# A change to a kernel

A Trainium2 kernel in Tile. Each change is traced through the code before it is run; then its result is given, and at the end why.

## The inputs

From the reference program:

~~~python
D_MODEL = 1024
BATCH = 1
SEQ = 256
DEPTH = 1
SSM_GROUP = 16
N_SSM_GROUPS = 32
SSM_WIDTH = SSM_GROUP * N_SSM_GROUPS
SSM_STATE = 64
DT_MIN = 0.001
DT_MAX = 0.1
N_HEADS = 8
HEAD_DIM = 64
ATTN_WIDTH = N_HEADS * HEAD_DIM
MOBA_BLOCK = 256
MOBA_TOPK = 3
Q_CHUNK = 128
ROPE_THETA = 10000.0
D_FF = 2816
RMS_EPS = 1e-6
NEG_INF = -1e30
IN_WIDTH = SSM_WIDTH + 3 * ATTN_WIDTH + 2 * D_MODEL
kernel_name = "hybrid_s5_moba_macaron_block"
_drawn_inputs = setup_inputs
def setup_inputs(seed: int = 0) -> dict:
    key = jax.random.key(seed)
    ks = iter(jax.random.split(key, 40))
    def nrm(shape, scale):
        return jax.random.normal(next(ks), shape, jnp.float32) * scale
    def gain(shape):
        return 1.0 + nrm(shape, 0.01)
    G, P, Hg = N_SSM_GROUPS, SSM_STATE, SSM_GROUP
    a_im_base = jnp.pi * jnp.arange(P, dtype=jnp.float32)
    return {
        "x": nrm((BATCH, SEQ, D_MODEL), 1.0),
        "ffn1_norm": gain((DEPTH, D_MODEL)),
        "ffn1_w_gate": nrm((DEPTH, D_MODEL, D_FF), D_MODEL ** -0.5),
        "ffn1_w_up": nrm((DEPTH, D_MODEL, D_FF), D_MODEL ** -0.5),
        "ffn1_w_down": nrm((DEPTH, D_FF, D_MODEL), D_FF ** -0.5),
        "mix_norm": gain((DEPTH, D_MODEL)),
        "w_in": nrm((DEPTH, D_MODEL, IN_WIDTH), D_MODEL ** -0.5),
        "ssm_a_re": -0.5 + nrm((DEPTH, G, P), 0.01),
        "ssm_a_im": a_im_base + nrm((DEPTH, G, P), 0.01),
        "ssm_b_re": nrm((DEPTH, G, P, Hg), (2.0 * Hg) ** -0.5),
        "ssm_b_im": nrm((DEPTH, G, P, Hg), (2.0 * Hg) ** -0.5),
        "ssm_c_re": nrm((DEPTH, G, Hg, P), (2.0 * P) ** -0.5),
        "ssm_c_im": nrm((DEPTH, G, Hg, P), (2.0 * P) ** -0.5),
        "ssm_d": nrm((DEPTH, SSM_WIDTH), 1.0),
        "ssm_log_dt": jax.random.uniform(next(ks), (DEPTH, G), jnp.float32, math.log(DT_MIN), math.log(DT_MAX)),
        "glu_w": nrm((DEPTH, SSM_WIDTH, SSM_WIDTH), SSM_WIDTH ** -0.5),
        "glu_b": nrm((DEPTH, SSM_WIDTH), 0.01),
        "w_branch_ssm": nrm((DEPTH, SSM_WIDTH, D_MODEL), SSM_WIDTH ** -0.5),
        "w_branch_attn": nrm((DEPTH, ATTN_WIDTH, D_MODEL), ATTN_WIDTH ** -0.5),
        "w_out": nrm((DEPTH, D_MODEL, D_MODEL), D_MODEL ** -0.5),
        "ffn2_norm": gain((DEPTH, D_MODEL)),
        "ffn2_w_gate": nrm((DEPTH, D_MODEL, D_FF), D_MODEL ** -0.5),
        "ffn2_w_up": nrm((DEPTH, D_MODEL, D_FF), D_MODEL ** -0.5),
        "ffn2_w_down": nrm((DEPTH, D_FF, D_MODEL), D_FF ** -0.5),
        "final_norm": gain((D_MODEL,)),
    }
def setup_inputs(seed=0):
    import zlib
    import numpy as np
    out = dict(_drawn_inputs(seed))
    spreads = {}
    factors = {'ffn1_norm': 8.0,
     'mix_norm': 8.0,
     'ssm_a_re': 64.0,
     'ssm_a_im': 41.36,
     'ssm_b_re': 60.816,
     'ssm_b_im': 59.384,
     'ssm_c_re': 59.76,
     'ssm_c_im': 59.6,
     'ssm_log_dt': 43.208,
     'glu_b': 200.0,
     'ffn2_norm': 199.436,
     'final_norm': 184.773}
    for name, (base, spread) in spreads.items():
        noise = np.random.default_rng([zlib.crc32(name.encode()), seed]).standard_normal(out[name].shape)
        drawn = base * np.exp(spread * noise) if base else spread * noise
        out[name] = __import__('jax').numpy.asarray(drawn.astype(out[name].dtype))
    for name, factor in factors.items():
        out[name] = (out[name] * factor).astype(out[name].dtype)
    return out
~~~

## The kernel

This version passes the check below.

~~~python
import math
from contextlib import ExitStack
import numpy as np
import concourse.bass as bass
import concourse.tile as tile
from concourse import mybir
from concourse._compat import with_exitstack
F32 = mybir.dt.float32
F32R = mybir.dt.float32r
I32 = mybir.dt.int32
AF = mybir.ActivationFunctionType
ALU = mybir.AluOpType
AX = mybir.AxisListType
PSUM = bass.MemoryType.PSUM
T = 256
D = 1024
KD = D // 128
FF = 2816
KF = FF // 128
SW = 512
NH = 8
HD = 64
NGP = 16
NC = 64
UT = 8
RB = 5
FH1, FH2 = 2, 1
RMS_EPS = 1e-6
NEG = -1e30
MAGIC = 12582912.0
TWO_PI = 2.0 * math.pi
C1 = 6.28125
C2 = math.floor((TWO_PI - C1) * 2.0 ** 18) / 2.0 ** 18
C3 = TWO_PI - C1 - C2
PI_LO = 3.1415925
TURN = 6.283185
EXP_C = [1.9875691500e-4, 1.3981999507e-3, 8.3334519073e-3, 4.1665795894e-2, 1.6666665459e-1, 5.0000001201e-1, 1.0]
RSQRT_MAGIC = float(0x5F1FFFF9)
RSQRT_A = 0.703952253
RSQRT_B = 2.38924456
_COLS = {}
_off = 0
for _n, _w in (("ident", 128), ("mask", 128), ("cos", T), ("sin", T), ("chunk", NC), ("eye32", 32),
               ("glub", 4), ("d", 4), ("are", NGP), ("aim", NGP), ("ldt", NGP)):
    _COLS[_n] = (_off, _off + _w)
    _off += _w
CONST_W = _off
@with_exitstack
def hybrid_layer(ctx: ExitStack, tc: tile.TileContext, xT, wst, consts, bc, out):
    nc = tc.nc
    V, S, G, PE = nc.vector, nc.scalar, nc.gpsimd, nc.tensor
    NU = wst.shape[0]
    cp = ctx.enter_context(tc.tile_pool(name="cp", bufs=1))
    ring = ctx.enter_context(tc.tile_pool(name="ring", bufs=RB))
    stg = ctx.enter_context(tc.tile_pool(name="stg", bufs=4))
    ev = ctx.enter_context(tc.tile_pool(name="ev", bufs=2))
    ps_m = ctx.enter_context(tc.tile_pool(name="ps_m", bufs=3, space=PSUM))
    ps_s = ctx.enter_context(tc.tile_pool(name="ps_s", bufs=2, space=PSUM))
    ps_a = ctx.enter_context(tc.tile_pool(name="ps_a", bufs=3, space=PSUM))
    ctx.enter_context(tc.manual_schedule())
    def tt(out, a, b, op=ALU.mult, eng=None):
        (eng or V).tensor_tensor(out=out, in0=a, in1=b, op=op)
    def ts(out, a, s1, op0, s2=None, op1=None, eng=None):
        if op1 is None:
            (eng or V).tensor_scalar(out=out, in0=a, scalar1=s1, scalar2=None, op0=op0)
        else:
            (eng or V).tensor_scalar(out=out, in0=a, scalar1=s1, scalar2=s2, op0=op0, op1=op1)
    def stt(out, a, s, b, op0, op1):
        V.scalar_tensor_tensor(out=out, in0=a, scalar=s, in1=b, op0=op0, op1=op1)
    def act(out, a, func=AF.Copy, **kw):
        S.activation(out=out, in_=a, func=func, **kw)
    xg = cp.tile([128, 4 * KD + KD * T], F32, name="xg")
    gn = xg[:, 0:4 * KD].rearrange("p (a k) -> p a k", a=4)
    x = xg[:, 4 * KD:].rearrange("p (k t) -> p k t", k=KD)
    cst = cp.tile([128, CONST_W], F32, name="cst")
    def const(n):
        return cst[:, _COLS[n][0]:_COLS[n][1]]
    ident = const("ident")
    ones = cp.tile([128, 128], F32, name="ones")
    V.memset(ones, 1.0)
    warm = cp.tile([128, 1], F32, name="warm")
    act(warm, ones[:, 0:1], AF.Silu)
    halfpi = cp.tile([128, 1], F32, name="halfpi")
    V.memset(halfpi, math.pi / 2)
    inv = cp.tile([128, T], F32, name="inv")
    inv_tm = cp.tile([128, 2], F32, name="inv_tm")
    nrm = cp.tile([128, 2, 2], F32, name="nrm")
    acc = cp.tile([128, T], F32, name="acc")
    staged, split = {}, {}
    state = {"load": 0, "hi": 0, "lo": 0, "back": 0, "at": -1}
    LA = RB - 1
    def cuts(n):
        return [0, 256, 512, 1024] if n == 0 else [0, 512, 1024] if n == 1 else [0, 1024]
    def load(n, i):
        if i == 0:
            staged[n] = stg.tile([128, UT * 128], F32, name="stage", tag="stage")
        c = slice(*cuts(n)[i:i + 2])
        nc.sync.dma_start(out=staged[n][:, c], in_=wst[n, :, c])
    def hi(n, i):
        if i == 0:
            split[n] = [ring.tile([128, UT * 128], F32R, name="wh", tag="wh"), None]
            split.pop(n - RB, None)
        c = slice(*cuts(n)[i:i + 2])
        act(split[n][0][:, c], staged[n][:, c])
    def lo(n, i):
        if i == 0:
            split[n][1] = ring.tile([128, UT * 128], F32R, name="wl", tag="wl")
        c = slice(*cuts(n)[i:i + 2])
        tt(split[n][1][:, c], staged[n][:, c], split[n][0][:, c], ALU.subtract)
    def load_to(u):
        while state["load"] <= min(u, NU - 1):
            load(state["load"], 0)
            state["load"] += 1
    def split_hi(u):
        while state["hi"] <= min(u, NU - 1):
            load_to(state["hi"])
            hi(state["hi"], 0)
            state["hi"] += 1
    def split_lo(u):
        while state["lo"] <= min(u, NU - 1):
            split_hi(state["lo"])
            lo(state["lo"], 0)
            staged.pop(state["lo"])
            state["lo"] += 1
    deferred = []
    hooks = {}
    def weight(n, cnt=1):
        u, s = divmod(n, UT)
        if u > state["at"]:
            state["at"] = u
            split_hi(u + LA - state["back"])
            split_lo(u + LA - 1 - state["back"])
            load_to(u + LA + 2)
            while deferred:
                deferred.pop(0)()
            if u in hooks:
                hooks.pop(u)()
        h, lo = split[u]
        return h[:, s * 128:(s + cnt) * 128], lo[:, s * 128:(s + cnt) * 128]
    pos = [0]
    def mm3(ps, n, xh, xl, start, stop):
        wh, wl = weight(n)
        PE.matmul(ps, wh, xh, start=start, stop=False)
        PE.matmul(ps, wh, xl, start=False, stop=False)
        PE.matmul(ps, wl, xh, start=False, stop=stop)
    def gemm(xh, xl, nk, ps=None):
        if ps is None:
            ps = ps_m.tile([128, T], F32, name="mm", tag="mm")
        for k in range(nk):
            mm3(ps, pos[0] + k, xh[:, k, :], xl[:, k, :], k == 0, k == nk - 1)
        pos[0] += nk
        return ps
    xh = cp.tile([128, KD, T], F32R, name="xh")
    xl = cp.tile([128, KD, T], F32R, name="xl")
    def split_x(k, g):
        act(xh[:, k, :], x[:, k, :], scale=gn[:, g, k:k + 1])
        stt(xl[:, k, :], x[:, k, :], gn[:, g, k:k + 1], xh[:, k, :], ALU.mult, ALU.subtract)
    def square(k, first, last=False):
        dst = acc if first else ev.tile([128, T], F32, name="sq", tag="sq")
        act(dst, x[:, k, :], AF.Square)
        if not first:
            tt(acc, acc, dst, ALU.add, eng=V if last else G)
    def norm(extra=None):
        pss = [ps_a.tile([128, 1], F32, name="nps", tag="at") for _ in range(2)]
        terms = [acc] if extra is None else [acc, extra]
        for n, a in enumerate(terms):
            for i in range(2):
                for o in (0, 64):
                    PE.matmul(pss[i][o:o + 64, :], a[:, i * 128 + o:i * 128 + o + 64], ones[:, 0:1],
                              start=n == 0, stop=n == len(terms) - 1)
        v, t, y = nrm[:, 0, :], nrm[:, 1, :], inv_tm
        for i in range(2):
            ts(v[:, i:i + 1], pss[i], 1.0 / D, ALU.mult, RMS_EPS, ALU.add)
        ts(y.bitcast(I32), v.bitcast(I32), -0.5, ALU.mult, RSQRT_MAGIC, ALU.add)
        tt(t, y, y)
        tt(t, t, v)
        stt(y, t, RSQRT_B, y, ALU.subtract, ALU.mult)
        tt(t, y, y)
        stt(t, t, RSQRT_A * RSQRT_A, v, ALU.mult, ALU.mult)
        ts(v, t, -0.375 * RSQRT_A, ALU.mult, 1.25 * RSQRT_A, ALU.add)
        tt(v, v, t)
        stt(y, v, 1.875 * RSQRT_A, y, ALU.subtract, ALU.mult)
    def spread(copy=True):
        dg = ev.tile([128, 2, 128], F32, name="dg", tag="sq")
        ps = ps_a.tile([128, T], F32, name="ips", tag="at")
        for i in range(2):
            ts(dg[:, i, :], ident, inv_tm[:, i:i + 1], ALU.mult)
        PE.matmul(ps, ones, dg.rearrange("p a b -> p (a b)"), start=True, stop=True)
        act(inv, ps)
        return ps
    def psum(i):
        if i % 2:
            return ps_a.tile([128, T], F32, name="mma", tag="at")
        return ps_m.tile([128, T], F32, name="mm", tag="mm")
    def ffn(pool, bg, parts, norm_at, done):
        kh = KF // parts
        for f in range(parts):
            ah = pool.tile([128, kh, T], F32R, name="ah", tag="ah")
            al = pool.tile([128, kh, T], F32R, name="al", tag="al")
            def finish(j, gs, up):
                tt(gs, gs, up)
                act(ah[:, j, :], gs)
                deferred.append(lambda o=al[:, j, :], a=gs, b=ah[:, j, :]: tt(o, a, b, ALU.subtract))
            def gated(gp):
                gs = ev.tile([128, T], F32, name="gs", tag="gs")
                tt(gs, gp, inv)
                act(gs, gs, AF.Silu)
                return gs
            for j in range(kh):
                if f == 0 and j < 2:
                    if j == 0:
                        first = [psum(i) for i in range(4)]
                        for k in range(KD):
                            for i in range(4):
                                mm3(first[i], pos[0], xh[:, k, :], xl[:, k, :], k == 0, k == KD - 1)
                                pos[0] += 1
                            if k == norm_at:
                                norm()
                        if norm_at is None:
                            norm()
                        spread()
                    gs = gated(first[2 * j])
                    finish(j, gs, first[2 * j + 1])
                else:
                    gs = gated(gemm(xh, xl, KD, psum(0)))
                    finish(j, gs, gemm(xh, xl, KD, psum(1)))
                bg(1.5)
            for m in range(KD):
                ps = gemm(ah, al, kh)
                t = ev.tile([128, T], F32, name="dn", tag="sg")
                stt(t, ps, 0.5, inv, ALU.mult, ALU.mult)
                tt(x[:, m, :], t, x[:, m, :], ALU.add)
                if f == parts - 1:
                    done(m)
                bg(0.8)
    def s5_build(pool, tab):
        bct = pool.tile([128, 4, NGP, 32], F32, name="bct")
        def fetch():
            nc.sync.dma_start(out=cst, in_=consts)
            nc.sync.dma_start(out=bct, in_=bc.rearrange("p (a g n) -> p a g n", a=4, g=NGP))
        hooks[2] = fetch
        br, bi, cr, ci = (bct[:, i] for i in range(4))
        sm = pool.tile([128, 48, NGP], F32, name="sm")
        ki = pool.tile([128, NGP], I32, name="ki")
        names = {}
        def s(n):
            if n not in names:
                names[n] = len(names)
            return sm[:, names[n], :]
        def pts(out, a, s1, op0, s2=None, op1=None):
            ts(out, a, s1, op0, s2, op1, eng=G)
        def ptt(out, a, b, op=ALU.mult):
            tt(out, a, b, op, eng=G)
        def pstt(out, a, s1, b, op0, op1):
            pts(s("tmp"), a, s1, op0)
            ptt(out, s("tmp"), b, op1)
        def exp(dst, src):
            a, b, r, p = s("ea"), s("eb"), s("er"), s("ep")
            pts(a, src, 88.0, ALU.min, -87.0, ALU.max)
            pts(b, a, 1.0 / math.log(2.0), ALU.mult, MAGIC, ALU.add)
            pts(b, b, MAGIC, ALU.subtract)
            pstt(r, b, -0.693359375, a, ALU.mult, ALU.add)
            pstt(r, b, 2.12194440e-4, r, ALU.mult, ALU.add)
            pts(p, r, EXP_C[0], ALU.mult)
            for c in EXP_C[1:]:
                pstt(p, p, c, r, ALU.add, ALU.mult)
            pts(p, p, 1.0, ALU.add)
            pts(ki, b, 127.0, ALU.add, 8388608.0, ALU.mult)
            ptt(dst, p, ki.bitcast(F32))
        def reduce(dst, src, t):
            pts(t, src, 1.0 / TWO_PI, ALU.mult, MAGIC, ALU.add)
            pts(t, t, MAGIC, ALU.subtract)
            pstt(dst, t, -C1, src, ALU.mult, ALU.add)
            pstt(dst, t, -C2, dst, ALU.mult, ALU.add)
            pstt(dst, t, -C3, dst, ALU.mult, ALU.add)
        yield 0.0
        are, aim = const("are"), const("aim")
        dt, y, t = s("dt"), s("y"), s("t")
        exp(dt, const("ldt"))
        ptt(t, aim, dt)
        reduce(y, t, s("k"))
        phi = s("phi")
        pts(t, y, 4.0, ALU.mult)
        reduce(phi, t, s("k"))
        pts(y, y, PI_LO, ALU.min, -PI_LO, ALU.max)
        u, uh, ul = s("u"), s("uh"), s("ul")
        pts(u, phi, 1.0 / TWO_PI, ALU.mult)
        pts(uh, u, 48.0, ALU.add)
        pts(uh, uh, 48.0, ALU.subtract)
        ptt(ul, u, uh, ALU.subtract)
        yk = s("yk")
        ptt(t, are, dt)
        mag = s("mag")
        exp(mag, t)
        den = s("den")
        ptt(den, are, are)
        ptt(t, aim, aim)
        ptt(den, den, t, ALU.add)
        sn, cs = s("sn"), s("cs")
        yield 8.0
        act(yk, y, AF.Abs)
        act(sn, y, AF.Sin)
        act(cs, yk, AF.Sin, scale=-1.0, bias=halfpi)
        m2, m4 = s("m2"), s("m4")
        ptt(m2, mag, mag)
        ptt(m4, m2, m2)
        pr, pi = {}, {}
        for d in range(1, 5):
            pr[d], pi[d] = s(f"pr{d}"), s(f"pi{d}")
        ptt(pr[1], mag, cs)
        ptt(pi[1], mag, sn)
        def cmul(o, a, b):
            ptt(s("q1"), pr[a], pr[b])
            ptt(s("q2"), pi[a], pi[b])
            ptt(s("q3"), pr[a], pi[b])
            ptt(s("q4"), pi[a], pr[b])
            ptt(pr[o], s("q1"), s("q2"), ALU.subtract)
            ptt(pi[o], s("q3"), s("q4"), ALU.add)
        nr, fr, fi = s("nr"), s("fr"), s("fi")
        V.reciprocal(out=den, in_=den)
        pts(nr, pr[1], -1.0, ALU.add)
        ptt(s("q1"), nr, are)
        ptt(s("q2"), pi[1], aim)
        ptt(s("q3"), pi[1], are)
        ptt(s("q4"), nr, aim)
        ptt(s("q1"), s("q1"), s("q2"), ALU.add)
        ptt(s("q3"), s("q3"), s("q4"), ALU.subtract)
        ptt(fr, s("q1"), den)
        ptt(fi, s("q3"), den)
        cmul(2, 1, 1)
        cmul(3, 2, 1)
        cmul(4, 2, 2)
        npr, npi = {}, {}
        for d in range(1, 5):
            npr[d], npi[d] = s(f"npr{d}"), s(f"npi{d}")
            pts(npr[d], pr[d], -1.0, ALU.mult)
            pts(npi[d], pi[d], -1.0, ALU.mult)
        shape = [128, NGP, NC]
        t1 = pool.tile(shape, F32, name="t1", tag="t1")
        t2 = pool.tile(shape, F32, name="t2", tag="t2")
        ch = const("chunk")[:, None, :].to_broadcast(shape)
        C = tab.tile(shape, F32, name="rotc", tag="rotc")
        Sn = tab.tile(shape, F32, name="rots", tag="rots")
        tt(C, uh[:, :, None].to_broadcast(shape), ch)
        yield 1.2
        tt(Sn, ul[:, :, None].to_broadcast(shape), ch)
        yield 1.2
        tt(t1, C, Sn, ALU.add)
        yield 1.2
        ts(t1, t1, MAGIC, ALU.add, MAGIC, ALU.subtract)
        yield 0.7
        tt(t1, C, t1, ALU.subtract)
        yield 1.2
        tt(t1, t1, Sn, ALU.add)
        yield 1.2
        act(t2, t1, AF.Abs)
        act(Sn, t1, AF.Sin, scale=TURN)
        act(C, t2, AF.Sin, scale=-TURN, bias=halfpi)
        M4 = tab.tile(shape, F32, name="m4t", tag="m4t")
        G.tensor_copy(M4, m4[:, :, None].to_broadcast(shape))
        G.memset(M4[:, :, 0:1], 0.0)
        yield 0.1
        w = [128, NGP, 32]
        q1 = pool.tile(w, F32, name="q1", tag="t1")
        q2 = pool.tile(w, F32, name="q2", tag="t2")
        def bcast(a):
            return a[:, :, None].to_broadcast(w)
        def cpair(dst, ar, ai, br_, bi_, op):
            n = ar.shape[1]
            a1, a2 = q1[:, :n], q2[:, :n]
            tt(a1, ar, br_)
            tt(a2, ai, bi_)
            tt(dst, a1, a2, op)
        bbr = pool.tile(w, F32, name="bbr")
        bbi = pool.tile(w, F32, name="bbi")
        cpair(bbr, br, bi, bcast(fr), bcast(fi), ALU.subtract)
        yield 1.9
        cpair(bbi, bi, br, bcast(fr), bcast(fi), ALU.add)
        yield 1.9
        Rt = [tab.tile([128, NGP, 128], F32, name=f"rt{i}", tag=f"rt{i}") for i in range(2)]
        Rp = pool.tile([128, 8, 4, 32], F32, name="rp")
        CA = [tab.tile([128, NGP, 5, 32], F32, name=f"ca{i}") for i in range(2)]
        Tt = tab.tile([128, NGP, 4, 32], F32, name="tt")
        G.memset(Tt, 0.0)
        def fill_r(part, half):
            sl = slice(8 * half, 8 * half + 8)
            w8 = [128, 8, 32]
            def b8(a):
                return a[:, sl, None].to_broadcast(w8)
            for e in range(4):
                o = Rp[:, :, 3 - e, :]
                if e == 0:
                    act(o, (bbr, bbi)[part][:, sl])
                elif part == 0:
                    cpair(o, bbr[:, sl], bbi[:, sl], b8(pr[e]), b8(pi[e]), ALU.subtract)
                else:
                    cpair(o, bbr[:, sl], bbi[:, sl], b8(pi[e]), b8(pr[e]), ALU.add)
                yield 1.0 if e else 0.1
        def turn_r(part, half):
            for b in range(2):
                ps = ps_s.tile([128, 4, 128], F32, name="rps", tag="s5")
                for i in range(4):
                    PE.transpose(ps[:, i, :], Rp[:, 4 * b + i].rearrange("p a b -> p (a b)"), ident)
                g0 = 8 * half + 4 * b
                act(Rt[part][:, g0:g0 + 4, :], ps)
                yield 0.3
        g1 = pool.tile(w, F32, name="g1")
        g2 = pool.tile(w, F32, name="g2")
        def fill_c(part):
            for e in range(5):
                o = CA[part][:, :, e, :]
                if e == 0:
                    ts(o, (cr, ci)[part], 1.0 if part == 0 else -1.0, ALU.mult, eng=G)
                    continue
                ptt(g1, cr, bcast((pr, npi)[part][e]))
                ptt(g2, ci, bcast((pi, npr)[part][e]))
                ptt(o, g1, g2, (ALU.subtract, ALU.add)[part])
        fill_c(0)
        fill_c(1)
        for part in range(2):
            for half in range(2):
                yield from fill_r(part, half)
                yield 2.0
                yield from turn_r(part, half)
        kps = ps_s.tile([128, 4, 128], F32, name="kps", tag="s5")
        for j in range(4):
            for part in range(2):
                for q in range(4):
                    PE.matmul(kps[32 * q:32 * q + 32, j, :], (bbr, bbi)[part][:, 4 * j + q, :],
                              CA[part][:, 4 * j + q, 0:4, :].rearrange("p a b -> p (a b)"),
                              start=part == 0, stop=part == 1)
        yield 1.9
        ed = pool.tile([128, 4, 32], F32, name="ed")
        tt(ed, const("eye32")[:, None, :].to_broadcast([128, 4, 32]),
           const("d")[:, :, None].to_broadcast([128, 4, 32]))
        tt(kps[:, :, 0:32], kps[:, :, 0:32], ed, ALU.add)
        yield 1.9
        Tv = Tt.rearrange("p (j q) t n -> p j q (t n)", q=4)
        for q in range(4):
            for sh in range(4):
                act(Tv[32 * sh:32 * sh + 32, :, q, 32 * sh:128], kps[32 * q:32 * q + 32, :, 0:128 - 32 * sh])
            yield 0.5
        tab_out.update(C=C, S=Sn, M4=M4, Rt=Rt, CA=CA, T=Tt)
    tab_out = {}
    def mixer(pool, tab):
        C, Sn, M4, Rt, CA, Tt = (tab_out[n] for n in ("C", "S", "M4", "Rt", "CA", "T"))
        def token_major(name, side):
            acc2 = [ps_m.tile([128, 512], F32, name=name, tag="mm") for _ in range(2)]
            for k in range(KD):
                wh, wl = weight(pos[0], 4)
                for i in range(2):
                    sl = slice(i * 128, (i + 1) * 128)
                    PE.matmul(acc2[i], xh[:, k, sl], wh, start=k == 0, stop=False)
                    PE.matmul(acc2[i], xh[:, k, sl], wl, start=False, stop=False)
                    PE.matmul(acc2[i], xl[:, k, sl], wh, start=False, stop=k == KD - 1)
                pos[0] += 4
                if k in side:
                    side[k]()
            return acc2
        up = token_major("up", {2: norm})
        spread()
        cosi, sini = const("cos"), const("sin")
        U = pool.tile([128, NGP, 2, 32], F32, name="U")
        for i in range(2):
            us = pool.tile([128, 512], F32, name="us5", tag="us5", bufs=2)
            act(us, up[i], scale=inv_tm[:, i:i + 1])
            V.transpose(out=U[:, :, i, :], in_=us.rearrange("p (g n) -> p g n", g=NGP))
        Uc = U.rearrange("p g i c -> p g (i c)")
        tt(cosi, cosi, inv)
        tt(sini, sini, inv)
        Wr = pool.tile([128, NGP, NC], F32, name="Wr", tag="Wr")
        Wi = pool.tile([128, NGP, NC], F32, name="Wi", tag="Wi")
        W2r, W2i = Wr, Wi
        X = tab.tile([128, 2, NGP, NC], F32, name="X", tag="rt0")
        Xr, Xi = X[:, 0], X[:, 1]
        G.memset(Xr[:, :, 0:1], 0.0)
        G.memset(Xi[:, :, 0:1], 0.0)
        def enter_state(h):
            sl = slice(8 * h, 8 * h + 8)
            bp = [ps_s.tile([128, 8, NC], F32, name="bps", tag="s5") for _ in range(2)]
            for g2 in range(2):
                o = slice(64 * g2, 64 * g2 + 64)
                for gp in range(8):
                    for part in range(2):
                        PE.matmul(bp[part][o, gp, :], Rt[part][:, 8 * h + gp, o], Uc[:, 8 * h + gp, :],
                                  start=True, stop=True)
            t1 = pool.tile([128, 8, NC], F32, name="z1", tag="z1", bufs=2)
            t2 = pool.tile([128, 8, NC], F32, name="z2", tag="z2", bufs=2)
            tt(t1, bp[0], C[:, sl])
            tt(t2, bp[1], Sn[:, sl])
            tt(Wr[:, sl], t1, t2, ALU.add)
            t1 = pool.tile([128, 8, NC], F32, name="z1", tag="z1", bufs=2)
            t2 = pool.tile([128, 8, NC], F32, name="z2", tag="z2", bufs=2)
            tt(t1, bp[1], C[:, sl])
            tt(t2, bp[0], Sn[:, sl])
            tt(Wi[:, sl], t1, t2, ALU.subtract)
        def flat(a):
            return a.rearrange("p g c -> p (g c)")
        def scan(h):
            sl = slice(8 * h, 8 * h + 8)
            for a, b in ((Wr, W2r), (Wi, W2i)):
                V.tensor_tensor_scan(out=flat(b[:, sl]), data0=flat(M4[:, sl]), data1=flat(a[:, sl]), initial=0.0,
                                     op0=ALU.mult, op1=ALU.add)
        def leave_state(h):
            sl = slice(8 * h, 8 * h + 8)
            n = NC - 1
            for dst, a, b, op, eng in ((Xr, W2r, W2i, ALU.subtract, V), (Xi, W2i, W2r, ALU.add, G)):
                t1 = pool.tile([128, 8, NC], F32, name="z1", tag="z1", bufs=2)
                t2 = pool.tile([128, 8, NC], F32, name="z2", tag="z2", bufs=2)
                tt(t1[:, :, 0:n], a[:, sl, 0:n], C[:, sl, 0:n], eng=eng)
                tt(t2[:, :, 0:n], b[:, sl, 0:n], Sn[:, sl, 0:n], eng=eng)
                tt(dst[:, sl, 1:NC], t1[:, :, 0:n], t2[:, :, 0:n], op, eng=eng)
        yt = {}
        def s5_out(j):
            yp = ps_s.tile([128, 4, 4, 32], F32, name="yps", tag="s5")
            ypf = yp.rearrange("p g t n -> p g (t n)")
            for gg in range(4):
                for term in range(3):
                    for par in range(2):
                        gp = 2 * (4 * j + gg) + par
                        if term == 0:
                            l, r = Xr[:, gp, :], CA[0][:, gp, 1:5, :]
                        elif term == 1:
                            l, r = Xi[:, gp, :], CA[1][:, gp, 1:5, :]
                        else:
                            l, r = Uc[:, gp, :], Tt[:, gp]
                        PE.matmul(ypf[64 * par:64 * par + 64, gg, :], l, r.rearrange("p a b -> p (a b)"),
                                  start=term == 0, stop=term == 2)
            yg = pool.tile([128, 4, 4, 32], F32, name="yg", tag="us5", bufs=2)
            act(yg.rearrange("p t g n -> p g t n"), yp, AF.Gelu_apprx_tanh)
            return yg
        def s5_turn(j, yg):
            if j == 0:
                yhl = tab.tile([128, 2, 4, T], F32R, name="yhl", tag="rt1")
                yt["h"], yt["l"] = yhl[:, 0], yhl[:, 1]
                yt["f"] = pool.tile([128, 4, T], F32, name="yf", tag="qks")
            yp = ps_s.tile([128, 4, 2, 2, 32], F32, name="ytp", tag="s5")
            for t in range(4):
                PE.transpose(yp[:, t].rearrange("p a i c -> p (a i c)"), yg[:, t].rearrange("p g n -> p (g n)"), ident)
            sl = slice(2 * j, 2 * j + 2)
            for i in range(2):
                act(yt["f"][:, sl, i * 128:(i + 1) * 128].rearrange("p a (t c) -> p a t c", t=4),
                    yp[:, :, :, i, :].rearrange("p t a c -> p a t c"))
            act(yt["h"][:, sl, :], yt["f"][:, sl, :])
            tt(yt["l"][:, sl, :], yt["f"][:, sl, :], yt["h"][:, sl, :], ALU.subtract)
        raw = {}
        def qk(name):
            raw[name + "s"] = pool.tile([128, 4, T], F32, name=name + "s", tag="qks")
            if name == "q":
                raw["q"] = qz.rearrange("p (m e) t -> p m e t", e=2)[:, :, 0, :]
            else:
                raw["k"] = pool.tile([128, 4, T], F32, name="k", tag="k")
            for m in range(4):
                ps = gemm(xh, xl, KD)
                act(raw[name][:, m, :], ps)
                yield
            for b in range(4):
                o = b ^ 1
                S.dma_start(out=raw[name + "s"][32 * b:32 * b + 32], in_=raw[name][32 * o:32 * o + 32])
            yield
        qz = pool.tile([128, NH, T], F32, name="qz")
        G.memset(qz.rearrange("p (m e) t -> p m e t", e=2)[0:64, :, 1, :], 0.0)
        def rope_q(m):
            t1 = pool.tile([128, T], F32, name="r1", tag="z1", bufs=2)
            t2 = pool.tile([128, T], F32, name="r2", tag="z2", bufs=2)
            tt(t1, raw["q"][:, m, :], cosi)
            tt(t2, raw["qs"][:, m, :], sini, eng=G)
            for e in range(2):
                o = slice(64 * e, 64 * e + 64)
                tt(qz[o, 2 * m + e, :], t1[o], t2[o], ALU.add)
            G.memset(qz[64:128, 2 * m, :], 0.0)
        def rope_k(m):
            t1 = pool.tile([128, T], F32, name="r1", tag="z1", bufs=2)
            t2 = pool.tile([128, T], F32, name="r2", tag="z2", bufs=2)
            tt(t1, raw["k"][:, m, :], cosi)
            tt(t2, raw["ks"][:, m, :], sini, eng=G)
            tt(raw["k"][:, m, :], t1, t2, ALU.add)
        mask = const("mask")
        at = {}
        def scores(h):
            sp = ps_a.tile([128, 3, 128], F32, name="sps", tag="at")
            kt = raw["k"][:, h // 2, :]
            PE.matmul(sp[:, 0, :], qz[:, h, 0:128], kt[:, 0:128], start=True, stop=True)
            PE.matmul(sp[:, 1:3, :].rearrange("p a b -> p (a b)"), qz[:, h, 128:256], kt, start=True, stop=True)
            dg = sp[:, 0:3:2, :]
            tt(dg, dg, mask[:, None, :].to_broadcast([128, 2, 128]), ALU.add)
            mx = ev.tile([128, 2], F32, name="mx", tag="mx")
            V.tensor_reduce(out=mx[:, 0:1], in_=sp[:, 0, :], axis=AX.X, op=ALU.max)
            V.tensor_reduce(out=mx[:, 1:2], in_=sp[:, 1:3, :].rearrange("p a b -> p (a b)"), axis=AX.X, op=ALU.max)
            ts(mx, mx, -0.125, ALU.mult)
            pt = pool.tile([128, 3, 128], F32, name="pt", tag="pt", bufs=3)
            sm = ev.tile([128, 2], F32, name="sme", tag="sme")
            act(pt[:, 0, :], sp[:, 0, :], AF.Exp, scale=0.125, bias=mx[:, 0:1], accum_out=sm[:, 0:1])
            act(pt[:, 1:3, :].rearrange("p a b -> p (a b)"), sp[:, 1:3, :].rearrange("p a b -> p (a b)"), AF.Exp,
                scale=0.125, bias=mx[:, 1:2], accum_out=sm[:, 1:2])
            return pt, sm
        def normalise(pt, sm):
            V.reciprocal(out=sm, in_=sm)
            act(pt[:, 0, :], pt[:, 0, :], scale=sm[:, 0:1])
            act(pt[:, 1:3, :], pt[:, 1:3, :], scale=sm[:, 1:2])
        def turn_p(pt):
            pp = ps_a.tile([128, 3, 128], F32, name="ptp", tag="at")
            for b in range(3):
                PE.transpose(pp[:, b, :], pt[:, b, :], ident)
            pq = pool.tile([128, 3, 128], F32, name="pq", tag="pq", bufs=3)
            act(pq, pp)
            return pq
        def pv(m, pqs):
            op = ps_a.tile([128, T], F32, name="ops", tag="at")
            for e in range(2):
                h = 2 * m + e
                PE.matmul(op[64 * e:64 * e + 64, :], at["v"][:, 0, 64 * h:64 * h + 64],
                          pqs[e][:, 0:2, :].rearrange("p a b -> p (a b)"), start=True, stop=False)
            for e in range(2):
                h = 2 * m + e
                PE.matmul(op[64 * e:64 * e + 64, 128:256], at["v"][:, 1, 64 * h:64 * h + 64],
                          pqs[e][:, 2, :], start=False, stop=True)
            act(at["h"][:, m, :], op)
            tt(at["l"][:, m, :], op, at["h"][:, m, :], ALU.subtract)
        sgb = pool.tile([128, KD, T], F32, name="sgb")
        at["h"] = at["l"] = None
        pend, pqs, ygs = {}, {}, {}
        gq = qk("q")
        gk = qk("k")
        for m in range(3):
            next(gq)
        enter_state(0)
        next(gq)
        next(gq)
        enter_state(1)
        scan(0)
        for m in range(4):
            next(gk)
            rope_q(m)
            if m == 1:
                scan(1)
        next(gk)
        def score(h):
            pend[h] = scores(h)
        def turn(h):
            pqs[h] = turn_p(pend.pop(h)[0])
        def norm_p(h):
            normalise(*pend[h])
        def weigh(m):
            pv(m, [pqs.pop(2 * m), pqs.pop(2 * m + 1)])
        def s5(j):
            ygs[j] = s5_out(j)
        vp = token_major("vp", {1: lambda: rope_k(0), 2: lambda: rope_k(1), 3: lambda: rope_k(2), 4: lambda: rope_k(3),
                                6: lambda: score(0)})
        at["v"] = tab.tile([128, 2, 512], F32, name="vsb", tag="m4t")
        score(1)
        norm_p(0)
        for i in range(2):
            act(at["v"][:, i, :], vp[i], scale=inv_tm[:, i:i + 1])
        leave_state(0)
        leave_state(1)
        at["h"] = tab.tile([128, 4, T], F32R, name="oh", tag="rotc")
        at["l"] = tab.tile([128, 4, T], F32R, name="ol", tag="rots")
        side = {m: [] for m in range(8)}
        for m in range(8):
            if m in (3, 5, 7):
                side[m] += [(weigh, (m - 3) // 2)]
            side[m] += [(turn, m)]
            if m < 6:
                side[m] += [(score, m + 2)]
            if m < 7:
                side[m] += [(norm_p, m + 1)]
        side[4] += [(s5, 0)]
        side[5] += [(s5, 1)]
        side[6] += [(lambda h: s5_turn(h, ygs[h]), 0)]
        side[7] += [(lambda h: s5_turn(h, ygs[h]), 1)]
        for m in range(8):
            ps = gemm(xh, xl, KD)
            tt(sgb[:, m, :], ps, inv)
            for f, h in side[m]:
                f(h)
        zh = pool.tile([128, 4, T], F32R, name="zh", tag="Wr")
        zl = pool.tile([128, 4, T], F32R, name="zl", tag="Wi")
        for m in range(4):
            ps = gemm(yt["h"], yt["l"], 4)
            if m == 0:
                weigh(3)
            for q in (2 * m, 2 * m + 1):
                act(sgb[:, q, :], sgb[:, q, :], AF.Sigmoid)
            sg = ev.tile([128, T], F32, name="sg", tag="sg")
            act(sg, ps, AF.Sigmoid, bias=const("glub")[:, m:m + 1])
            tt(sg, sg, yt["f"][:, m, :])
            act(zh[:, m, :], sg)
            tt(zl[:, m, :], sg, zh[:, m, :], ALU.subtract)
        for m in range(8):
            ps = gemm(at["h"], at["l"], 4)
            tt(sgb[:, m, :], sgb[:, m, :], ps)
        gs = {}
        def gate(m):
            ps = gemm(xh, xl, KD)
            gs[m] = ev.tile([128, T], F32, name="gs", tag="gs")
            tt(gs[m], ps, inv)
            act(gs[m], gs[m], AF.Sigmoid)
        gate(0)
        for m in range(8):
            if m < 7:
                gate(m + 1)
            ps = gemm(zh, zl, 4)
            t = gs.pop(m)
            tt(t, t, ps)
            tt(sgb[:, m, :], t, sgb[:, m, :], ALU.add)
            for q in ([m] if m == 7 else range(7) if m == 6 else []):
                act(xh[:, q, :], sgb[:, q, :])
                tt(xl[:, q, :], sgb[:, q, :], xh[:, q, :], ALU.subtract)
    def load_x(k0, k1):
        c = slice(0 if k0 == 0 else 4 * KD + k0 * T, 4 * KD + k1 * T)
        nc.sync.dma_start(out=xg[:, c], in_=xT[:, c])
    load_x(0, 1)
    load(0, 0)
    load(0, 1)
    load_x(1, 2)
    load(0, 2)
    load_x(2, 4)
    load(1, 0)
    load(1, 1)
    load_x(4, 6)
    load(2, 0)
    load_x(6, 8)
    load(3, 0)
    for k, parts in ((0, ((0, 0), (0, 1))), (1, ((0, 2),)), (2, ((1, 0),)), (3, ((1, 1),)), (4, ()), (5, ((2, 0),)),
                     (6, ()), (7, ((3, 0),))):
        split_x(k, 0)
        for n, i in parts:
            hi(n, i)
            lo(n, i)
        if k >= 4:
            square(k - 4, k == 4, True)
    for k in range(4, KD):
        square(k, False, True)
    state.update(load=4, hi=4, lo=4)
    def idle(n):
        pass
    with tc.tile_pool(name="tab", bufs=1) as tab:
        with tc.tile_pool(name="f1", bufs=1) as f1:
            gen = s5_build(f1, tab)
            next(gen)
            def after_ffn1(m):
                split_x(m, 1)
                square(m, m == 0, m == KD - 1)
            owed = [0.0]
            def bg(budget):
                owed[0] += budget
                while owed[0] > 0:
                    owed[0] -= next(gen, 1e9)
            ffn(f1, bg, FH1, None, after_ffn1)
            for _ in gen:
                pass
        with tc.tile_pool(name="mx", bufs=1) as mxp:
            mixer(mxp, tab)
            for m in range(8):
                ps = gemm(xh, xl, KD)
                tt(x[:, m, :], ps, x[:, m, :], ALU.add)
                square(m, m == 0, m == KD - 1)
    with tc.tile_pool(name="f2", bufs=1) as f2:
        for k in range(KD):
            split_x(k, 2)
        last = ev.tile([128, T], F32, name="last", tag="us")
        def after_ffn2(m):
            if m < KD - 1:
                square(m, m == 0)
            else:
                tt(last, x[:, m, :], x[:, m, :])
            act(x[:, m, :], x[:, m, :], scale=gn[:, 3, m:m + 1])
        ffn(f2, idle, FH2, 4, after_ffn2)
        norm(last)
        ips = spread()
        for k in range(KD):
            tt(x[:, k, :], x[:, k, :], *((inv, ALU.mult, G) if k in (2, 5, 7) else (ips,)))
        for k in range(0, KD, 2):
            nc.sync.dma_start(out=out[:, k:k + 2, :], in_=x[:, k:k + 2, :])
def _perm():
    col = np.arange(T)
    i, r = np.divmod(col, 128)
    s, c = np.divmod(r, 32)
    return i * 128 + 4 * c + s
def _feature_perm():
    f = np.arange(SW)
    ft, r = np.divmod(f, 128)
    j, par = np.divmod(ft, 2)
    gg, n = np.divmod(r, 32)
    gp = 2 * (4 * j + gg) + par
    return gp * 32 + n
def _tiles(w):
    k, n = w.shape
    return w.reshape(k // 128, 128, n // 128, 128).transpose(0, 2, 1, 3)
def kernel(**inputs):
    import concourse.bacc as _bacc
    from concourse.bass_utils import run_bass_kernel_spmd as _run
    a = {n: np.asarray(v) for n, v in inputs.items()}
    perm, fp = _perm(), _feature_perm()
    def cols(w):
        t = _tiles(w)
        return t.transpose(1, 0, 2, 3).reshape(-1, 128, 128)
    def rows(w):
        return _tiles(w).reshape(-1, 128, 128)
    def swiglu_w(n, parts):
        kh = KF // parts
        g, u = _tiles(a[n + "_w_gate"][0]), _tiles(a[n + "_w_up"][0])
        gu = np.stack([g.transpose(1, 0, 2, 3), u.transpose(1, 0, 2, 3)], axis=1)
        dn = a[n + "_w_down"][0]
        seq = []
        for f in range(parts):
            part = gu[f * kh:(f + 1) * kh]
            if f == 0:
                seq.append(part[:2].transpose(2, 0, 1, 3, 4).reshape(-1, 128, 128))
                part = part[2:]
            seq += [part.reshape(-1, 128, 128), cols(dn[f * kh * 128:(f + 1) * kh * 128])]
        return seq
    wi = a["w_in"][0]
    o = np.cumsum([0, SW, NH * HD, NH * HD, NH * HD, D, D])
    wu, wq, wk, wv, wgs, wga = (wi[:, o[i]:o[i + 1]] for i in range(6))
    glu = a["glu_w"][0][fp][:, fp]
    gates = cols(wgs).reshape(KD, KD, 128, 128)
    branch = cols(a["w_branch_ssm"][0][fp]).reshape(KD, 4, 128, 128)
    mixed = [gates[0]]
    for m in range(KD):
        mixed += [gates[m + 1], branch[m]] if m < KD - 1 else [branch[m]]
    stream = swiglu_w("ffn1", FH1) + [
        rows(wu), cols(wq), cols(wk), rows(wv), cols(wga), cols(glu),
        cols(a["w_branch_attn"][0])] + mixed + [cols(a["w_out"][0])] + swiglu_w("ffn2", FH2)
    wst = np.concatenate(stream, axis=0)
    nu = wst.shape[0] // UT
    wst = np.ascontiguousarray(wst.reshape(nu, UT, 128, 128).transpose(0, 2, 1, 3)).reshape(nu, 128, UT * 128)
    xT = a["x"][0][perm].T.reshape(KD, 128, T).transpose(1, 0, 2).reshape(128, -1)
    gains = np.concatenate([a[n].reshape(KD, 128).T for n in ("ffn1_norm", "mix_norm", "ffn2_norm", "final_norm")], axis=1)
    pos = perm.astype(np.float32)
    freq = (np.float32(10000.0) ** (-np.arange(0, HD, 2, dtype=np.float32) / np.float32(HD))).astype(np.float32)
    ang = (pos[None, :] * freq[:, None]).astype(np.float32)
    cos, sin = np.cos(ang), np.sin(ang)
    p128 = perm[:128]
    mask = np.where(p128[None, :] <= p128[:, None], np.float32(0.0), np.float32(NEG))
    def pairs(w):
        return np.broadcast_to(w, (NGP * 2, 64)).reshape(NGP, 128).T
    parts = {
        "ident": np.eye(128), "mask": mask, "cos": np.tile(cos, (4, 1)),
        "sin": np.concatenate([-sin, sin, -sin, sin]), "chunk": np.broadcast_to(np.arange(NC), (128, NC)),
        "eye32": np.tile(np.eye(32), (4, 1)), "glub": a["glu_b"][0][fp].reshape(4, 128).T,
        "d": a["ssm_d"][0].reshape(4, 128).T, "are": pairs(a["ssm_a_re"][0]), "aim": pairs(a["ssm_a_im"][0]),
        "ldt": pairs(a["ssm_log_dt"][0][:, None]),
    }
    consts = np.concatenate([parts[n].astype(np.float32) for n in _COLS], axis=1)
    def padded(w):
        z = np.zeros((NGP, 2, 64, 2, 16), np.float32)
        w = w.reshape(NGP, 2, 64, 16)
        for g in range(2):
            z[:, g, :, g, :] = w[:, g]
        return z.reshape(NGP, 128, 32).transpose(1, 0, 2).reshape(128, -1)
    bc = np.concatenate([padded(a["ssm_b_re"][0]), padded(a["ssm_b_im"][0]),
                         padded(a["ssm_c_re"][0].transpose(0, 2, 1)), padded(a["ssm_c_im"][0].transpose(0, 2, 1))], axis=1)
    host = {"xT": np.concatenate([gains, xT], axis=1), "wst": wst, "consts": consts, "bc": bc}
    nc = _bacc.Bacc("TRN2", target_bir_lowering=False, num_devices=1)
    arrays, args = {}, []
    for n, v in host.items():
        v = np.ascontiguousarray(v, dtype=np.float32)
        arrays[f"in_{n}_dram"] = v
        args.append(nc.dram_tensor(f"in_{n}_dram", v.shape, F32, kind="ExternalInput").ap())
    args.append(nc.dram_tensor("out_0_dram", (128, KD, T), F32, kind="ExternalOutput").ap())
    with tile.TileContext(nc) as tc:
        hybrid_layer(tc, *args)
    r = _run(nc, [arrays], core_ids=[0])
    got = r.results[0]["out_0_dram"]
    y = np.empty((T, D), np.float32)
    y[perm] = got.transpose(2, 1, 0).reshape(T, D)
    return y.reshape(1, T, D)
~~~

## The check

Each version is built for the chip and then run in the instruction-level simulator with its race detector on. The run must end, and the outputs must be finite and agree with the reference within bounds. A version can fail by a data race, a semaphore race, a deadlock, NaN or inf, wrong values, a read of memory that it has not written, or a refusal by the build. The simulator fills memory that was never written with NaN and refuses most reads of bytes that still belong to an earlier tile. Tile gives a tile its slot at its first write; tiles of one tag take their slots in the order in which the code first writes them, while other ready work may be reordered; a deadlock over slots is found when the kernel is built. The race detector takes semaphore waits and drains, with what follows from them, as order. Queue order serves between TensorE's matmuls and transposes, except in the row-tile case below; on another engine it does not order a compute instruction's write after an earlier compute instruction's read, whatever the distance. It also counts as data races, when nothing orders them, two engines on one PSUM bank and 32-partition quadrant, reads included; two matmuls from different row tiles of one tiling mode into one bank and quadrant; and two Pool instructions in which different Q7 cores both read or both write the same 16 partitions, the cores being counted from each operand's start partition. A wait on an engine's compute instruction covers its earlier compute instructions. Most reads of SBUF or PSUM bytes last written under another tensor's name are refused, padding included.

## Change 1, to the kernel above

~~~diff
--- before.py
+++ after.py
@@ -161,8 +161,12 @@
         if not first:
             tt(acc, acc, dst, ALU.add, eng=V if last else G)
     def norm(extra=None):
-        pss = [ps_a.tile([128, 1], F32, name="nps", tag="at") for _ in range(2)]
-        terms = [acc] if extra is None else [acc, extra]
+        if extra is None:
+            ps = ps_a.tile([128, 2], F32, name="nps", tag="at")
+            pss, terms = [ps[:, 0:1], ps[:, 1:2]], [acc]
+        else:
+            pss = [ps_a.tile([128, 1], F32, name="nps", tag="at") for _ in range(2)]
+            terms = [acc, extra]
         for n, a in enumerate(terms):
             for i in range(2):
                 for o in (0, 64):
@@ -216,13 +220,21 @@
                                 pos[0] += 1
                             if k == norm_at:
                                 norm()
+                            if norm_at is not None and k == norm_at + 2:
+                                spread()
                         if norm_at is None:
                             norm()
-                        spread()
+                    if norm_at is None:
+                        continue
                     gs = gated(first[2 * j])
                     finish(j, gs, first[2 * j + 1])
                 else:
-                    gs = gated(gemm(xh, xl, KD, psum(0)))
+                    gate = gemm(xh, xl, KD, psum(0))
+                    if f == 0 and j == 2 and norm_at is None:
+                        spread()
+                        for i in range(2):
+                            finish(i, gated(first[2 * i]), first[2 * i + 1])
+                    gs = gated(gate)
                     finish(j, gs, gemm(xh, xl, KD, psum(1)))
                 bg(1.5)
             for m in range(KD):
@@ -458,7 +470,6 @@
                     side[k]()
             return acc2
         up = token_major("up", {2: norm})
-        spread()
         cosi, sini = const("cos"), const("sin")
         U = pool.tile([128, NGP, 2, 32], F32, name="U")
         for i in range(2):
@@ -466,8 +477,6 @@
             act(us, up[i], scale=inv_tm[:, i:i + 1])
             V.transpose(out=U[:, :, i, :], in_=us.rearrange("p (g n) -> p g n", g=NGP))
         Uc = U.rearrange("p g i c -> p g (i c)")
-        tt(cosi, cosi, inv)
-        tt(sini, sini, inv)
         Wr = pool.tile([128, NGP, NC], F32, name="Wr", tag="Wr")
         Wi = pool.tile([128, NGP, NC], F32, name="Wi", tag="Wi")
         W2r, W2i = Wr, Wi
@@ -622,7 +631,11 @@
         pend, pqs, ygs = {}, {}, {}
         gq = qk("q")
         gk = qk("k")
-        for m in range(3):
+        next(gq)
+        spread()
+        tt(cosi, cosi, inv)
+        tt(sini, sini, inv)
+        for m in range(2):
             next(gq)
         enter_state(0)
         next(gq)
~~~

### Trace

1. The hunks in order.
 - `norm`: without `extra`, one `[128, 2]` PSUM tile (pool `ps_a`, tag "at") replaces two `[128, 1]` tiles. With `extra` nothing changes.
 - `ffn`, first branch: `spread()` moves to `k == norm_at + 2` when `norm_at` is set. When it is None, both j = 0 and j = 1 leave through `continue`, skipping `gated`, `finish` and `bg(1.5)`.
 - `ffn`, second branch: at f = 0, j = 2 with `norm_at` None, `spread()` and the two postponed `finish(i, gated(...), ...)` calls run after the gate gemm and before `gated(gate)`. Tags touched: "at", "mm", "sq", "gs" (`ev`, 2 buffers).
 - `mixer`: `spread()` and the scaling of `cosi` and `sini` move behind the first `next(gq)`; the loop of three becomes one plus two.

2. `norm`: do two columns in one bank lose data through the start flag? With `terms = [acc]` every matmul is `start=n == 0` and `stop=n == len(terms) - 1`, so both are True and each group is one matmul. The order is i=0,o=0; i=0,o=64; i=1,o=0; i=1,o=64. The Trainium skill's PSUM page says that such a start clears the has_written bits and not the data, so column 0 survives the start for column 1. The outputs at o = 0 and 64 are different column tiles with the full K = 128, so no two row tiles meet. VectorE's `ts(v[:, i:i+1], pss[i], ...)` reads a tile that Tile tracks by bank, so it is ordered with the matmuls. Every byte read is written: 64 + 64 partitions in both columns.

3. Second FFN, `norm_at` = 4. Tag "at" holds `first[1]` and `first[3]`, and the third slot goes to `nps`. At k = 6 `spread()` runs: its `ips` takes the slot that `nps` frees after the two `ts` reads, which need nothing later. `dg` takes a "sq" slot whose old readers are earlier squares. PE then goes on with k = 7. `inv` is written before `gated(first[0])` reads it. j = 0 and j = 1 do not `continue`, since `norm_at` is not None. The weight numbering `pos[0]` is unchanged. This call holds.

4. First FFN, PSUM. After j = 0, `first[0]` and `first[2]` hold two of the three "mm" slots, and `first[1]` and `first[3]` two of the three "at" slots. `nps` takes the third "at" slot and frees it. At j = 2 the gate gemm takes the third "mm" slot, and `ips` the third "at" slot. The up gemm's `psum(1)` comes after `ips` is copied by `act(inv, ps)`. PSUM has room as long as the postponed finishes proceed.

5. First FFN, tag "gs". Is each buffer free when the next `gs` is first written? `finish` does `tt(gs, gs, up)`, `act(ah[:, j, :], gs)`, then appends `lambda o=al[:, j, :], a=gs, ...: tt(o, a, b, ALU.subtract)` to `deferred`. The last reader of `gs` is thus emitted only inside `weight`, on `if u > state["at"]`, by `while deferred: deferred.pop(0)()`.

 Before the change: the first four products use weights 0 to 31, units 0 to 3. j = 0 makes gs0 and j = 1 makes gs1, with two lambdas queued. j = 2 begins with `gemm`, so weight 32 gives u = 4 > 3 and both lambdas are emitted; only then does `gated` write gs2. Two buffers sufficed.

6. The same trip after the change. j = 0: units 0 to 3, `norm()`, `continue`. j = 1: `continue`. j = 2: `gate = gemm(...)` uses weights 32 to 39; u = 4 empties a `deferred` list that holds nothing. Then:
 - `spread()`;
 - i = 0: gs0 written, `finish` queues lambda0 (reads gs0);
 - i = 1: gs1 written, `finish` queues lambda1 (reads gs1);
 - `gs = gated(gate)`: gs2, third tile of a tag with `bufs=2`, first written by `tt(gs, gp, inv)` on VectorE;
 - the up gemm: weight 40, u = 5, and only here are lambda0 and lambda1 emitted, also on VectorE.

 No `weight` call lies between the two `finish` calls and `gated(gate)`; `bg` calls none either and comes later.

7. Does anything free gs0 earlier? A slot's release depends on all accessors of its tile, and lambda0 is an accessor. So gs2's write needs lambda0 finished. lambda0 stands after gs2's write in the VectorE code order, and `tc.manual_schedule()` is entered for the whole kernel. If that keeps each engine's order as written, VectorE waits at gs2's write for an instruction behind it: a cycle over slots. If ready work of the same engine may pass a blocked first write, lambda0, which needs only gs0 and `ah[:, 0, :]`, could be lifted and the cycle would open. The body of `manual_schedule` is not printed.

8. What do the printed lines suggest? The kernel queues the subtractions by hand so that they land later in VectorE's stream, which has most point when emission order is the engine's order. The tags "pt" and "pq" are kept within their buffers in code order: `turn(m)` before `score(m + 2)` for "pt", `weigh` before the fourth "pq". The old `norm` at k = 4 wrote its second "at" tile before its first was read in code order, but there the writer is TensorE and the reader VectorE, so engine order alone had no cycle. Step 6 is the only place found where the blocked write and the freeing read share one engine. The weight splits `lo` for later units are emitted on VectorE behind gs2 as well.

9. Later trips: j = 3 starts with a gate gemm at u = 6, which flushes j = 2's lambda; steady state is as before. The j < 2 bypass is confined to f = 0. The lost `bg` budget is made up by `for _ in gen: pass`, and `fetch` still runs at u = 2.

10. Mixer. Does anything read `inv`, `cosi` or `sini` before the moved block? The `us` copy uses `inv_tm`, set by `norm`; `next(gq)` copies raw products with `act(raw[name][:, m, :], ps)`. `rope_q`, `rope_k` and the `sgb` products come later. The q gemm takes the third "mm" slot beside `up`. The new place is in order.

11. Weighing. `norm`, the second FFN and the mixer hold. The fault is the third "gs" tile at j = 2 of the first FFN, written ahead of the two queued reads that must free a slot on the same engine. With the manual schedule kept in code order it is met on every schedule and while the kernel is being built; the remaining doubt is whether the scheduler may pull the queued subtraction forward. The forecast is a deadlock over the "gs" slots.

Verdict before the run: it deadlocks (chance of passing: 24 in 100).

### Result

The version deadlocked.

~~~text
DeadlockException: Deadlock detected!
Tile gs_370 (needed by I-371, InstTensorTensor from kernel.py::62) is waiting for a slot of tag 'gs' (without tag= or offset=, a tile's tag is its name) of pool 'ev' (bufs=2); all of that tag's slots are held by gs_360, gs_365.
Tile stage_486 (needed by I-487, InstDMACopy from kernel.py::98) is waiting for a slot of tag 'stage' (without tag= or offset=, a tile's tag is its name) of pool 'stg' (bufs=4); all of that tag's slots are held by stage_249, stage_281, stage_328, stage_378.
If the tiles on a line above must be live at the same time, raise bufs= for their tag or give some of them another tag.
  line 876, in kernel: with tile.TileContext(nc) as tc:
~~~

## Trying a fix

Step 6 found it: gs_370 is its gs2; gs_360 and gs_365, holding both slots, are its gs0 and gs1. The stage_486 line likely follows, as later `lo` splits stand behind gs2. The queued subtractions must be emitted before `gated(gate)`, without a third buffer.

~~~diff
--- before.py
+++ after.py
@@ -235,4 +235,6 @@
                         for i in range(2):
                             finish(i, gated(first[2 * i]), first[2 * i + 1])
+                        while deferred:
+                            deferred.pop(0)()
                     gs = gated(gate)
                     finish(j, gs, gemm(xh, xl, KD, psum(1)))
~~~

Both subtractions now precede gs2's first write on VectorE and need only gs0, gs1 and their `ah` copies, all emitted earlier, so a slot comes free and the later splits can free the stage slots. No buffer is added and the values stay the same. PSUM has a third slot in each of "mm" and "at". The remaining risk is a second fault in the moved `spread()` calls or the shared norm tile. Chance of passing: 88 in 100.

The patched version passed the check.

The pass confirms that emitting both queued subtractions before `gated(gate)` cures the fault. The same run carried the moved `spread()` calls and the shared norm tile, and it found no fault in them. It gives up the postponement of two subtractions. Only the first is needed to free a slot for the third tile, so the second is a little early.

## Why change 1 failed

The deciding rule is that a slot frees only after its tile's last accessor, here the queued subtraction. The message shows that on VectorE the blocked first write was not passed by the later read that would free it. Before the change, the `weight` call of the j = 2 gate `gemm` stood between the second `finish` and the third first write, and emitted both reads there.

On a chip. The build stops while the instructions are being ordered, so no program exists and nothing reaches a chip.

The trace in hindsight. The forecast was right, and for the true cause. Steps 5 to 7 decided it, and they hold: the queued subtraction counts as an accessor, and no `weight` call lies between the postponed `finish` calls and `gated(gate)`.

Step 7 left open what `manual_schedule` does, its body not being printed, and step 8 argued from the kernel's style. The result settles that doubt for this write. Step 8's note that later `lo` splits are emitted behind the third tile fits the message's "stage" line, though the trace did not foresee that line. The trace named no second fault, and the patched version showed none.

To carry over. When a change postpones work that allocates a tag's tiles, count how many of them are first written before the point that emits their last reader. If, under `tc.manual_schedule()`, that reader stands behind those writes on the same engine, as one queued in a list like `deferred` can, the count must not exceed `bufs`.
